# A change to a kernel

A Trainium2 kernel in Tile. Each change is traced through the code before it is run; then its result is given, and at the end why.

## The inputs

From the reference program:

~~~python
D_MODEL = 1024
BATCH = 1
SEQ = 1024
DEPTH = 4
N_MIXERS = 3
EPS = 1e-6
N_A = (DEPTH + 2) // 3
N_B = (DEPTH + 1) // 3
N_C = DEPTH // 3
HG_HEADS = 8
HG_DK = D_MODEL // HG_HEADS
HG_DV = D_MODEL // HG_HEADS
HG_CHUNK = 64
HG_IN = 4 * D_MODEL
SW_HEADS = 16
SW_KV_HEADS = 4
SW_GROUP = SW_HEADS // SW_KV_HEADS
SW_DH = 64
SW_WINDOW = 128
SW_BLOCK = 128
SW_QW = SW_HEADS * SW_DH
SW_KVW = SW_KV_HEADS * SW_DH
SW_IN = 2 * SW_QW + 2 * SW_KVW
ROPE_THETA = 10000.0
POS_OFFSET_MAX = 4096
GD_QK_HEADS = 8
GD_V_HEADS = 16
GD_DK = 128
GD_DV = 128
GD_CONV = 4
GD_CHUNK = 64
GD_QKW = GD_QK_HEADS * GD_DK
GD_VW = GD_V_HEADS * GD_DV
GD_QKV = 2 * GD_QKW + GD_VW
GD_IN = GD_QKV + GD_VW + 2 * GD_V_HEADS
kernel_name = 'hybrid_hgrn2_swa_sink_gdn_interleaved'
~~~

The reference program's inputs, by name, type and shape:

~~~text
x: float32 [1, 1024, 1024]
c: float32 [1, 1024]
positions: int32 [1, 1024]
hgrn_lb: float32 [4, 1024]
ada_w: float32 [4, 1024, 3072]
ada_b: float32 [4, 3072]
norm_g: float32 [4, 1024]
hg_in_w: float32 [2, 1024, 4096]
hg_out_w: float32 [2, 1024, 1024]
hg_onorm: float32 [2, 128]
sw_in_w: float32 [1, 1024, 2560]
sw_out_w: float32 [1, 1024, 1024]
sw_qnorm: float32 [1, 64]
sw_knorm: float32 [1, 64]
sw_sinks: float32 [1, 16]
gd_in_w: float32 [1, 1024, 6176]
gd_out_w: float32 [1, 2048, 1024]
gd_conv_w: float32 [1, 4, 4096]
gd_a_log: float32 [1, 16]
gd_dt_bias: float32 [1, 16]
gd_onorm: float32 [1, 128]
~~~

## The kernel

This version passes the check below. Parts that the changes do not touch are left out, as marked.

~~~python
import math
from contextlib import ExitStack, nullcontext
import numpy as np
import concourse.bass as bass
import concourse.tile as tile
from concourse import mybir
from concourse.masks import make_identity
from concourse._compat import with_exitstack
F32 = mybir.dt.float32
F32R = mybir.dt.float32r
BF16 = mybir.dt.bfloat16
I32 = mybir.dt.int32
U8 = mybir.dt.uint8
AF = mybir.ActivationFunctionType
ALU = mybir.AluOpType
AX = mybir.AxisListType
PSUM = bass.MemoryType.PSUM
P = 128
T = 1024
D = 1024
KT = D // P
HT = 512
NC = HT // P
EPS = 1e-6
RSQRT_MAGIC = float(0x5F3759DF)
RAW, WB = 3, 4
NB = {"n_acc": 1, "n_sq": 2}
GB = {"k": 5, "q": 4, "kt": 4, "v": 4, "tmp": 2, "tb": 4, "of": 2, "f256": 4, "ot": 1}
SB = {"q": 2, "tmp": 4, "qhi": 2, "pth": 2, "sm": 2, "zs": 2, "of": 3}
EO, EW, EV = 60, 150, 300
PRH, PRS, PR = 150, 200, (150, 150)
SPH, SPS = 0.2, 0.4
BURST = 4000
NS = 11, 16, 10
ZL = ((2, 1), (3, 0)), ((3, 1),), ((4, 0),), ((4, 1), (5, 0)), ((5, 1),), ((6, 0),), ((6, 1), (7, 0, 1)), ()
def drain(g):
    for _ in g:
        pass
def chain(*gs):
    for g in gs:
        yield from g
def take(g, n):
    for _ in range(n):
        c = next(g, None)
        if c is None:
            return
        yield c
def weave(tc, *streams):
    live = [[g, tot, b, e - b, b, pr] for g, tot, b, e, pr in streams]
    while live:
        s = min(live, key=lambda x: x[4])
        if s[5]:
            with tc.high_priority(offset=s[5]):
                c = next(s[0], None)
        else:
            c = next(s[0], None)
        if c is None:
            live.remove(s)
        else:
            s[4] += c * s[3] / s[1]
class Trunk:
    def __init__(self, ctx, tc, ins):
        self.ctx, self.tc, self.nc, self.ins = ctx, tc, tc.nc, ins
        pool = lambda name, bufs=1, **k: ctx.enter_context(tc.tile_pool(name=name, bufs=bufs, **k))
        self.const = pool("const")
        self.big = pool("big")
        self.wp = pool("wp")
        self.adap = pool("adap")
        self.sm = pool("sm")
        self.ps = pool("ps", space=PSUM)
        self.np_, self.pb, self.pw, self.pe = 0, 3, 0, 0
        self.dram = pool("dram", space=bass.MemoryType.DRAM)
        self.xd = self.dram.tile([D, T], F32, name="xd")
        self.od = [self.dram.tile([D * (1 + n), T], F32, name=f"od{n}") for n in range(2)]
        self.pd = self.dram.tile([D, T], F32, name="pd")
        self.zd = self.dram.tile([2 * D, T], F32, name="zd")
# ... lines 77 to 80 left out
    def hslot(self, name):
        return self.big.tile([P, KT, HT], F32R, name=name, tag="h", bufs=4)
    def xslot(self, name, dt=F32):
        return self.big.tile([P, KT, HT], dt, name=name, tag="x", bufs=2)
    def open_x(self, hf):
        self.x[hf] = self.xslot(f"x{hf}")
    def early(self, g, pe=0, eo=EO, ew=EW):
        self.pw, self.pe = ew, pe
        with self.tc.high_priority(offset=eo):
            drain(g)
        self.pw = self.pe = 0
    def open_norm(self):
        self.nst = ExitStack()
        self.np = self.nst.enter_context(self.tc.tile_pool(name="np", bufs=1, reuse_waits="tile", side="right"))
    def spill_x(self, hf):
        sl = slice(hf * HT, (hf + 1) * HT)
        self.nc.sync.dma_start(self.xd.rearrange("(k p) t -> p k t", p=P)[:, :, sl], self.x[hf])
    def fill_x(self, hf):
        self.open_x(hf)
        self.due |= {(hf, j) for j in range(KT)}
    def block(self, hf, j):
        return self.x[hf][:, j, :], self.xd[j * P:(j + 1) * P, hf * HT:(hf + 1) * HT]
    def keep_x(self, hf, j):
        if self.more:
            x, d = self.block(hf, j)
            self.nc.gpsimd.dma_start(d, x)
    def burst(self):
        return self.tc.high_priority(offset=BURST)
    def tied(self, mms):
        with self.burst():
            first = mms[0]()
            with self.tc.issue_after(first.ins):
                for m in mms[1:]:
                    m()
    def psum(self, tag, name, bufs):
        return self.ps.tile([P, HT], F32, name=name, tag=tag, bufs=bufs)
    def proj_ps(self, name):
        self.np_ = (self.np_ + 1) % self.pb
        return self.psum("ta" if self.np_ == 2 else "proj", name, 1 if self.np_ == 2 else 2)
    def rsqrt(self, x, n, tag, pool=None):
        nc, pool = self.nc, pool or self.sm
        y = pool.tile([P, n], F32, name="rs_y", tag=tag + "y", bufs=2)
        t = pool.tile([P, n], F32, name="rs_t", tag=tag + "t", bufs=2)
        nc.vector.tensor_scalar(y.bitcast(I32), x.bitcast(I32), -0.5, RSQRT_MAGIC, ALU.mult, ALU.add)
        for _ in range(3):
            nc.vector.scalar_tensor_tensor(t, y, -0.5, x, ALU.mult, ALU.mult)
            nc.vector.tensor_tensor(t, t, y, ALU.mult)
            nc.vector.scalar_tensor_tensor(y, t, 1.5, y, ALU.add, ALU.mult)
        return y
    def load_w(self, src, scale=None, pool=None):
        nc, pool = self.nc, pool or self.wp
        shape = list(src.shape)
        raw = self.wp.tile([P, HT], F32, name="w_raw", tag="raw", bufs=RAW)
        hi = pool.tile([P, HT], F32R, name="w_hi", tag="whi", bufs=WB)
        lo = pool.tile([P, HT], F32R, name="w_lo", tag="wlo", bufs=WB)
        raw, hi, lo = (x[:, :math.prod(shape[1:])] for x in (raw, hi, lo))
# ... lines 137 to 149 left out
    def load_cols(self, w, c0, scale=None):
        return [self.load_w(w[:, a:min(a + 4, w.shape[1]), c0:c0 + P], scale) for a in range(0, w.shape[1], 4)]
    def load_tm(self, w, c0):
        return [self.load_w(w[:, 2 * a:2 * a + 2, c0:c0 + 256]) for a in range(4)]
    def load_wide(self, w, c0, pool):
        return [self.load_w(w[:, k, c0:c0 + HT], None, (None, pool)[k % 2]) for k in range(KT)]
    def preload(self, w, cols):
        w = w.rearrange("(k p) n -> p k n", p=P)
        self.pre.update((c0, self.load_cols(w, c0)) for c0 in cols)
    def mm3(self, out, a, b, start, stop):
        mm = self.nc.tensor.matmul
        mm(out, a[0], b[0], start=start, stop=False)
        mm(out, a[0], b[1], start=False, stop=False)
        mm(out, a[1], b[0], start=False, stop=stop)
    def setup(self, tmp):
        nc, const, ins = self.nc, self.const, self.ins
        self.ident = const.tile([P, P], F32, name="ident")
        make_identity(nc, self.ident)
        self.ones = const.tile([P, P], F32, name="ones")
        nc.vector.memset(self.ones, 1.0)
        self.mod = const.tile([P, 4, 24], F32, name="mod")
        rows = tmp.tile([96, P], F32, name="rows")
# ... lines 172 to 176 left out
        brows = tmp.tile([96, P], F32, name="brows")
        nc.sync.dma_start(brows, ins["ada_b"].rearrange("l (k p) -> (l k) p", p=P))
        self.par = const.tile([P, 96], F32, name="par")
# ... lines 180 to 183 left out
        self.adab = const.tile([P, 96], F32, name="adab")
        nc.vector.tensor_copy(self.adab, pt[:, 128:224])
        self.cT = self.par[:, 64:72]
        self.gcol = const.tile([P, 4, 8], F32, name="gcol")
        lb = self.par[:, 32:64].rearrange("p (l k) -> p l k", l=4)
        m = tmp.tile([P, 8], F32, name="lb_m")
        e = tmp.tile([P, 4, 8], F32, name="lb_e")
        s = tmp.tile([P, 8], F32, name="lb_s")
# ... lines 192 to 203 left out
        self.lb = const.tile([P, 8], F32, name="lb")
# ... lines 205 to 208 left out
        self.omlb = const.tile([P, 8], F32, name="omlb")
        nc.vector.tensor_scalar(self.omlb, self.lb, -1.0, 1.0, ALU.mult, ALU.add)
    def conv_taps(self, sp):
        nc = self.nc
        rows = sp.tile([P, P], F32, name="taps_in")
        nc.sync.dma_start(rows, self.ins["gd_conv_w"][0].rearrange("j (c p) -> (j c) p", p=P))
        pt = self.psum("tr", "taps_ps", 1)
        nc.tensor.transpose(pt[:, :P], rows, self.ident)
        self.taps = self.const.tile([P, P], F32, name="taps")
        nc.vector.tensor_copy(self.taps, pt[:, :P])
    def level_masks(self):
        nc, const = self.nc, self.const
        si, ti, a, b = (self.np.tile([P, P], I32, name=f"lm{n}") for n in range(4))
# ... lines 222 to 224 left out
        lmask = const.tile([P, 7 * 64], U8, name="lmask")
        self.eye32 = const.tile([P, P], F32, name="eye32")
# ... lines 227 to 240 left out
    def fetch_x(self, hf, xts):
        x = self.ins["x"].rearrange("o t d -> (o t) d")
        for c in range(NC):
            self.nc.sync.dma_start(xts[c], x[(hf * NC + c) * P:(hf * NC + c + 1) * P, :])
    def load_x(self, sp, hf, xts, sq):
        nc = self.nc
        self.open_x(hf)
        ssq = sp.tile([P, NC], F32, name=f"x_ssq{hf}")
# ... lines 249 to 275 left out
    def rope_tables(self, sp):
        nc, ins = self.nc, self.ins
        tmp = lambda name: sp.tile([P, 8, 32], F32, name="rope_" + name, tag="rope_" + name, bufs=1)
        pi = sp.tile([8, P], I32, name="pos_i", tag="pos_i", bufs=1)
        pf = sp.tile([8, P], F32, name="pos_f", tag="pos_f", bufs=1)
# ... lines 281 to 284 left out
        pos = sp.tile([P, 8], F32, name="pos", tag="pos", bufs=1)
        nc.vector.tensor_copy(pos, pt[:, :8])
        invf = sp.tile([P, 32], F32, name="invf", tag="invf", bufs=1)
# ... lines 288 to 316 left out
        for nm, sc in (("sw_qnorm", 0.125), ("sw_knorm", 1.0)):
            g = sp.tile([P, 64], F32, name="g_" + nm, tag="g", bufs=1)
# ... lines 319 to 322 left out
            self.rope.append(self.dram.tile([P, 1024], F32, name="rope_" + nm))
# ... lines 324 to 334 left out
    def ada_load(self, i, part):
        w = self.ins["ada_w"][i].rearrange("(k p) n -> p k n", p=P)
        wk = self.hslot("ada_w0").bitcast(F32)
        for g in range(2):
            self.nc.sync.dma_start(wk[:, 4 * g:4 * g + 4, :], w[:, 4 * g:4 * g + 4, part * HT:(part + 1) * HT])
        return wk
# ... lines 341 to 354 left out
    def ada_step(self, acc, w, k):
        c = self.cT[:, k:k + 1]
        if k == 0:
            self.nc.vector.tensor_scalar(acc, w, c, None, ALU.mult)
        else:
            self.step = self.nc.vector.scalar_tensor_tensor(acc, w, c, acc, ALU.mult, ALU.add)
    def ada(self, i, parts):
# ... lines 362 to 364 left out
        red = self.adap.tile([P, 3, 16], F32, name="ada_red", tag="red", bufs=1)[:, :p1 - p0]
        for part in parts:
            acc = self.adap.tile([P, HT], F32, name="ada_acc", tag="acc", bufs=1)
            for k in range(KT):
                wt = self.wp.tile([P, HT], F32, name="ada_w", tag="raw", bufs=RAW)
# ... lines 370 to 372 left out
            at = self.wp.tile([P, HT], F32, name="ada_t", tag="raw", bufs=RAW)
# ... lines 374 to 385 left out
    def ada_cols(self, i, part, acc):
        nc = self.nc
        pm = self.psum("tr", "ada_ps", 1)
        for j in range(4):
            nc.tensor.matmul(pm[:, j:j + 1], acc[:, j * P:(j + 1) * P], self.ones[:acc.shape[0], 0:1], start=True, stop=True)
        c0 = part * 4
        nc.vector.tensor_tensor(self.mod[:, i, c0:c0 + 4], pm[:, 0:4], self.adab[:, i * 24 + c0:i * 24 + c0 + 4], ALU.add)
        if part in (2, 3):
            self.scales(i, c0 - 8, 4)
    def scales(self, i, g0, n):
        g = self.par[:, i * 8 + g0:i * 8 + g0 + n]
        self.nc.vector.scalar_tensor_tensor(self.gcol[:, i, g0:g0 + n], self.mod[:, i, 8 + g0:8 + g0 + n], 1.0, g, ALU.add, ALU.mult)
    def shift(self, i, k):
        return self.mod[:, i, k:k + 1]
    def gate(self, i, k):
        return self.mod[:, i, 16 + k:17 + k]
    def norm_stats(self, hf, ssq=None):
        nc = self.nc
        x = self.x[hf]
        tmp = lambda name: self.np.tile([P, HT], F32, name=name, tag=name, bufs=NB[name])
        ms = self.sm.tile([P, NC], F32, name="n_ms", tag="n_ms", bufs=2)
# ... lines 407 to 426 left out
    def norm_apply(self, i, hf, rb):
        nc = self.nc
        x = self.x[hf]
        self.hhi[hf], self.hlo[hf] = self.hslot("hhi"), self.hslot("hlo")
        hhi, hlo = self.hhi[hf], self.hlo[hf]
        for k in range(KT):
            t = self.psum("lev", "n_t", 2) if hf else self.np.tile([P, HT], F32, name="n_t", tag="n_sq", bufs=NB["n_sq"])
            G, S = self.gcol[:, i, k:k + 1], self.shift(i, k)
            nc.vector.scalar_tensor_tensor(t, x[:, k, :], G, rb, ALU.mult, ALU.mult)
            self.piece = nc.scalar.activation(hhi[:, k, :], t, AF.Identity, bias=S)
            nc.vector.scalar_tensor_tensor(hlo[:, k, :], t, S, hhi[:, k, :].bitcast(F32), ALU.add, ALU.subtract)
            yield 1
    def turns(self):
        t, self.turn = self.turn, None
        if t:
            t()
    def proj_fm(self, w, c0, evac, halves=(0, 1)):
        w = self.pre.pop(c0, None) or self.load_cols(w, c0)
        for hf in halves:
# ... lines 446 to 456 left out
            self.tc.cur_priority = n + self.pe
    def rest(self, i, w_out, ks, os, hf, scale=None):
        ws = [[self.load_w(w_out[k * P:(k + 1) * P, a * HT:(a + 1) * HT], scale) for a in range(2)] for k in ks]
        for j in range(KT):
            ps = self.proj_ps("out_ps")
            for n, (w, o) in enumerate(zip(ws, os)):
                a = [x[:, (j % 4) * P:(j % 4 + 1) * P] for x in w[j // 4]]
                self.mm3(ps, a, o, n == 0, n == len(ws) - 1)
                yield 650
            xj = self.x[hf][:, j, :]
            self.nc.vector.scalar_tensor_tensor(xj, ps, self.gate(i, j), xj, ALU.mult, ALU.add)
            self.keep_x(hf, j)
    def gdn(self, i, side):
# ... lines 470 to 472 left out
        gp = st.enter_context(self.tc.tile_pool(name="gdn", bufs=1, reuse_waits="tile"))
        U, H, C = 8, 16, 8
        bufs = GB
        def tl(tag, dt=F32):
            return gp.tile([P, HT], dt, name=f"gd_{tag}", tag=tag, bufs=bufs[tag])
        def small(name, n=H * C, bufs=1):
            return gp.tile([P, n], F32, name="gd_" + name, tag="gd_" + name, bufs=bufs)
        wab = gp.tile([P, 2 * KT, 64], F32R, name="gd_wab", tag="blk", bufs=1)[:, :KT, :]
        raw = self.wp.tile([P, HT], F32, name="w_raw", tag="raw", bufs=RAW)[:, :KT * 32].rearrange("p (k n) -> p k n", k=KT)
# ... lines 482 to 485 left out
        cmask = gp.tile([P, P], F32, name="gd_cmask")
# ... lines 487 to 489 left out
        ddr = self.dram.tile([H, T], F32, name="dd")
        def decays():
            ab = tl("tmp")
            abT = gp.tile([P, T], F32, name="gd_abT", tag="blk", bufs=1)[:64]
# ... lines 494 to 551 left out
        Z = gp.tile([P, 16, 64], F32, name="gd_Z")
        nc.gpsimd.memset(Z, 0.0)
        def conv(dd, hf, ps, ct, out):
            xs = gp.tile([P, HT + 3], F32, name="gd_xs", tag="xs", bufs=2)
# ... lines 556 to 563 left out
            if hf == 0:
                dd["halo", ct] = gp.tile([P, 3], F32, name="gd_halo", tag="halo", bufs=3)
# ... lines 566 to 575 left out
        def trans(x, name):
            pt = self.psum("tr", name, 1)
            for c in range(NC):
                cs = slice(c * P, (c + 1) * P)
                nc.tensor.transpose(pt[:, cs], x[:, cs], self.ident)
            return pt
        def sumsq(dd, pt, c0):
            sq = tl("tb")
            for c in range(NC):
                cs = slice(c * P, (c + 1) * P)
                nc.scalar.activation(sq[:, cs], pt[:, cs], AF.Square, accum_out=dd["ms"][:, c0 + c:c0 + c + 1])
        def proj_kq(u, dd, halves=((0, 1),)):
            if not dd:
                dd.update(k=[0, 0], q=[0, 0], kt=[0, 0], v={})
                dd["ms"] = gp.tile([P, 2 * C], F32, name="gd_ms", tag="ms", bufs=2)
            def ev_k(hf, ps):
                dd["k"][hf] = tl("k")
                conv(dd, hf, ps, 8 + u, dd["k"][hf])
                def turn():
                    pt = trans(dd["k"][hf], "ktr_ps")
                    dd["kt"][hf] = tl("kt")
                    nc.scalar.copy(dd["kt"][hf], pt)
                    sumsq(dd, pt, hf * NC)
                return turn
            def ev_q(hf, ps):
                dd["q"][hf] = tl("q")
                conv(dd, hf, ps, u, dd["q"][hf])
                return lambda: sumsq(dd, trans(dd["q"][hf], "qtr_ps"), C + hf * NC)
# ... lines 604 to 610 left out
            t8 = lambda name, n=C: gp.tile([P, n], F32, name="gd_" + name, tag=name, bufs=2 if name in ("r2", "gn") else 3)
# ... lines 612 to 625 left out
        def proj_v(u, dd):
            for a in range(2):
                def ev(hf, ps, a=a):
                    vT = tl("tb")
                    conv(dd, hf, ps, 16 + 2 * u + a, vT)
                    def turn():
                        pt = trans(vT, "vtr_ps")
                        v = dd["v"][a, hf] = tl("v")
                        for c in range(NC):
                            cs = slice(c * P, (c + 1) * P)
                            nc.scalar.activation(v[:, cs], pt[:, cs], AF.Copy, scale=dd["ir"][:, hf * NC + c:hf * NC + c + 1])
                    return turn
                yield from self.proj_fm(w_in, 2 * D + (2 * u + a) * P, ev)
            self.turns()
        def proj_z(u, dd, halves=(0, 1)):
            for a in range(2):
                def ev(hf, ps):
                    th = tl("tb")
                    nc.scalar.activation(th, ps, AF.Tanh, scale=0.5)
                    nc.vector.scalar_tensor_tensor(th, th, 1.0, ps, ALU.add, ALU.mult)
                    nc.sync.dma_start(place(self.zd, 2 * u + a, hf), th)
                yield from self.proj_fm(w_in, 4 * D + (2 * u + a) * P, ev, halves)
        def inverse(u, dd):
# ... lines 649 to 651 left out
            ab_ = self.dram.tile([64, 1024], F32, name="ablk", tag="ablk", bufs=2)
            tb_ = self.dram.tile([P, HT], F32, name="tblk", tag="tblk", bufs=2)
# ... lines 654 to 681 left out
            A = gp.tile([P, 1024], F32, name="gd_A", tag="blk", bufs=1)
            Tb = gp.tile([P, HT], F32, name="gd_Tb", tag="Tb", bufs=1)
# ... lines 684 to 700 left out
            Tc = gp.tile([P, 16, 32], F32, name="gd_Tc", tag="Tc", bufs=1)
# ... lines 702 to 706 left out
            Uc = gp.tile([P, 16, 32], F32, name="gd_Uc", tag="Uc", bufs=1)
            nc.vector.transpose(Uc.rearrange("p g i -> p (g i)"), Tc.rearrange("p g i -> p (g i)"))
            yield 4000
            R = [slice(b * 32, b * 32 + 32) for b in range(4)]
# ... lines 711 to 713 left out
            N = 16
# ... lines 715 to 749 left out
        def finish(u, dd, hf, ot, ms):
            sc = dd["sc"][:, hf * NC:(hf + 1) * NC]
            f = gp.tile([P, 2, NC], F32, name="gd_f", tag="f", bufs=2)
            s2 = gp.tile([P, NC], F32, name="gd_s2", tag="s2", bufs=2)
# ... lines 754 to 767 left out
        def scan(u, dd):
            S = None
            f256 = lambda name: gp.tile([P, 256], F32, name="gd_" + name, tag="f256", bufs=bufs["f256"])
            hd = [slice(a * P, (a + 1) * P) for a in range(2)]
            for n in range(C):
                hf, c = n // NC, n % NC
                if c == 0:
                    ot = gp.tile([P, NC, 256], F32, name="gd_ot", tag="ot", bufs=bufs["ot"])
                    ms = gp.tile([P, 2, NC], F32, name="gd_oms", tag="oms", bufs=2)
# ... lines 777 to 795 left out
                if n < C - 1:
                    pS = self.psum("ta", "S_ps", 1)
                    nc.tensor.matmul(pS[:, 0:256], dd["kt"][hf][:, cs], ws, start=True, stop=True)
                    Sn = gp.tile([P, 256], F32, name="gd_S", tag="S", bufs=2)
# ... lines 800 to 804 left out
                    S = Sn
# ... lines 806 to 817 left out
                if c == NC - 1:
                    yield from finish(u, dd, hf, ot, ms)
        w_out, od, on = ins["gd_out_w"][0], self.od[1], self.par[:, 74:75]
        ds = [dict() for _ in range(U)]
        self.parts = 4
        self.early(chain(proj_kq(0, ds[0], ((0,),)), proj_z(1, ds[1], (0,)), proj_z(2, ds[2], (0,))), EV)
        drain(self.last)
        decays()
        drain(proj_kq(0, ds[0], ((1,),)))
        weave(self.tc, (inverse(0, ds[0]), 28000, 0, 0.8, 100),
              (chain(proj_z(0, ds[0], (1,)), proj_v(0, ds[0]), proj_z(1, ds[1], (1,)), proj_kq(1, ds[1])), 62400, 0, 1, 0))
        self.pb = 2
        for u in range(U):
            cs = [proj_z(x, ds[x], hv) for x, *hv in ZL[u]]
            tot = 10400 * sum(len(z) - 1 for z in ZL[u])
            if u + 2 < U:
                cs.append(proj_kq(u + 2, ds[u + 2]))
                tot += 20800
            if u + 1 < U:
                cs.append(proj_v(u + 1, ds[u + 1]))
                tot += 20800
            st_ = [(scan(u, ds[u]), 18000, 0, 1, PR[0])]
            if u + 1 < U:
                st_.append((inverse(u + 1, ds[u + 1]), 28000, 0, 1, PR[1]))
            else:
                self.fill_x(0)
                cs += [self.out_load(od, 0, KT, 0, gp, "tmp", 2, (self.zd, "tb", bufs["tb"])), self.out_mm(i, w_out, 0, KT, 0, on), self.out_load(od, 0, KT, 1, gp, "tmp", 2, (self.zd, "tb", bufs["tb"]))]
                tot += 41600
            weave(self.tc, *st_, (chain(*cs), tot, 0, 1, 0), (take(side, NS[2]), NS[2], 0, 1, 0))
        drain(side)
        st.close()
        st = ExitStack()
        tp = st.enter_context(self.tc.tile_pool(name="gdo", bufs=1, reuse_waits="tile"))
        self.fill_x(1)
        yield chain(self.out_mm(i, w_out, 0, KT, 1, on), self.out_load(od, KT, KT, 0, tp, "o_in", 3, (self.zd, "o_z", 3)),
                    self.out_mm(i, w_out, KT, KT, 0, on, True), self.out_load(od, KT, KT, 1, tp, "o_in", 3, (self.zd, "o_z", 3)))
        yield self.out_mm(i, w_out, KT, KT, 1, on, True)
        st.close()
        self.pb = 3
    def hgrn2(self, i, side):
        j = i // 3
        w_in = self.ins["hg_in_w"][j].rearrange("(k p) n -> p k n", p=P)
        w_out, od, on = self.ins["hg_out_w"][j], self.od[0], self.par[:, 72 + j:73 + j]
        st = ExitStack()
        mp = st.enter_context(self.tc.tile_pool(name=f"hg{i}", bufs=1, reuse_waits="tile"))
        nc = self.nc
        H, HA, NG = 8, 7, 4 * NC
        bufs = {"X": 1, "q": 3, "f": 2, "kg": 3, "qf": 3, "tmp": 3, "zs": 4, "kht": 1, "k0": 2}
        def tl(tag, dt=F32):
            return mp.tile([P, HT], dt, name=f"hg_{tag}", tag=tag, bufs=bufs[tag])
        def proj(h, d, parts, halves=(0, 1)):
            def ev_q(hf, ps):
                sg = tl("tmp")
                nc.scalar.activation(sg, ps, AF.Sigmoid)
                d["q", hf] = mp.tile([P, NG, 48], F32, name="hg_q", tag="q", bufs=bufs["q"])
                gr = lambda x: x.rearrange("p (g t) -> p g t", g=NG)
                nc.vector.tensor_tensor(d["q", hf][:, :, :32], gr(ps), gr(sg), ALU.mult)
            def ev_f(hf, ps):
                f, kg, qf, k0 = tl("f"), tl("kg"), tl("qf"), tl("k0")
                nc.scalar.activation(f, ps, AF.Sigmoid)
                nc.scalar.activation(k0, ps, AF.Sigmoid, scale=-1.0)
                if i:
                    om, lb = self.omlb[:, h:h + 1], self.lb[:, h:h + 1]
                    nc.vector.tensor_scalar(f, f, om, lb, ALU.mult, ALU.add)
                    nc.vector.tensor_scalar(k0, k0, om, None, ALU.mult)
                f2, k2, g2 = (x.rearrange("p (n b) -> p n b", b=2) for x in (f, k0, kg))
                nc.scalar.copy(g2[:, :, 1], k2[:, :, 1])
                nc.vector.tensor_tensor(g2[:, :, 0], k2[:, :, 0], f2[:, :, 1], ALU.mult)
                q = d["q", hf]
                qv = q[:, :, :32].rearrange("p g (n b) -> p g n b", b=2)
                fv, wv = (x.rearrange("p (g n b) -> p g n b", g=NG, b=2) for x in (f, qf))
                nc.vector.tensor_tensor(q[:, :, 32:], qv[:, :, :, 1], fv[:, :, :, 1], ALU.mult)
                nc.vector.tensor_tensor(wv[:, :, :, 0], qv[:, :, :, 0], fv[:, :, :, 0], ALU.mult)
                nc.vector.tensor_tensor(wv[:, :, :, 1], q[:, :, 32:], fv[:, :, :, 0], ALU.mult)
                d["f", hf], d["kg", hf], d["qf", hf], d["k0", hf] = f, kg, qf, k0
            def ev_z(hf, ps):
                sg = tl("tmp")
                nc.scalar.activation(sg, ps, AF.Sigmoid)
                d["zs", hf] = tl("zs")
                nc.vector.tensor_tensor(d["zs", hf], ps, sg, ALU.mult)
            for p in parts:
                yield from self.proj_fm(w_in, "qfvz".index(p) * D + h * P, {"q": ev_q, "f": ev_f, "z": ev_z}[p], halves)
        ats = [mp.tile([P, NC, P], F32, name=f"hg_at{n}") for n in range(2)]
        for t in ats:
            nc.gpsimd.memset(t, 0.0)
        tl("zs"), tl("kht"), mp.tile([P, NC * 7 * 32], F32, name="hg_X", tag="hg_X", bufs=bufs["X"])
        vs, v7 = [None, None], [mp.tile([P, NC, P], F32, name=f"hg_v7{n}") for n in range(2)]
        def proj_v(m):
            def ev(tt, ps):
                hf, c = divmod(tt, NC)
                if vs[hf] is None:
                    vs[hf] = self.xslot("hg_v").rearrange("p (c a) n -> p c (a n)", a=2)
                n = HT - m * P
                nc.scalar.copy(vs[hf][:, c, m * HT:m * HT + n], ps[:, :n])
                if m:
                    nc.scalar.copy(v7[hf][:, c, :], ps[:, n:])
            yield from self.proj_wide(self.load_wide(w_in, 2 * D + m * HT, mp), ev, range(2 * NC))
        value = lambda h, hf: v7[hf] if h == H - 1 else vs[hf][:, :, h * P:(h + 1) * P]
        v4 = lambda x, o: x.rearrange(f"p ({o} r) -> p c b r", c=NC, b=4)
        pend = []
        def gate():
            h, hf, z = pend.pop()
            rows = (slice(h * P, (h + 1) * P), slice(hf * HT, (hf + 1) * HT))
            t = tl("tmp")
            nc.sync.dma_start(t, self.pd[rows])
            nc.vector.tensor_tensor(v4(z, "c b"), v4(t, "b c"), v4(z, "c b"), ALU.mult)
            nc.sync.dma_start(od[rows], z)
        def mix(h, d, halves=(0, 1)):
            S = d.get("S")
            for hf in halves:
                q, f, kg, qf = (d[x, hf] for x in ("q", "f", "kg", "qf"))
                v = value(h, hf)
                k0 = d["k0", hf]
                at = ats[hf]
                A = mp.tile([P, P], F32, name="hg_A", tag="hg_A", bufs=2)
                def products(*xks):
                    pl = self.psum("lev", "lev_ps", 2)[:, :192 * len(xks)].rearrange("p (n t) -> p n t", t=192)
                    def mm(n, c, g):
                        (x, k), gs = xks[n], slice(g * 32, (g + 1) * 32)
                        return nc.tensor.matmul(pl[gs, n, c * 48:(c + 1) * 48], k[:, c * P + g * 32:c * P + (g + 1) * 32], x[:, 4 * c + g, :], start=True, stop=True)
                    self.tied([lambda n=n, c=c, g=g: mm(n, c, g) for n in range(len(xks)) for c in range(NC) for g in range(4)])
                    return pl
                fv = f.rearrange("p (n b) -> p n b", b=2)
                F = mp.tile([P, HT // 2], F32, name="hg_F", tag="hg_F", bufs=2)
                nc.vector.tensor_tensor(F, fv[:, :, 0], fv[:, :, 1], ALU.mult)
                for l in (1, 3, 5):
                    j = 1 << l
                    nq = HT // (4 * j)
                    qv, kv = (x.rearrange("p (n b j) -> p n b j", b=4, j=j) for x in (qf, kg))
                    Fv = F.rearrange("p (n b) -> p n b", b=4)
                    bc = lambda b0, b1, w: Fv[:, :, b0:b1, None].to_broadcast([P, nq, w, j])
                    nx = 7 if j == 32 else 6
                    X = mp.tile([P, NC * 7 * 32], F32, name="hg_X", tag="hg_X", bufs=bufs["X"])[:, :nq * nx * j]
# ... lines 951 to 954 left out
                    if j < 32:
                        xg = X.rearrange("p (g t) -> p g t", g=NG)
                        pl = products((xg, kg), (q, k0)) if l == 1 else products((xg, kg))
                        if l == 1:
                            pv = pl[:, 1].rearrange("p (c t) -> p c t", c=NC)
# ... lines 960 to 967 left out
                    else:
                        for g in range(4):
                            gs = slice(g * 32, (g + 1) * 32)
                            nc.scalar.copy(at[gs, :, gs], A[gs].rearrange("p (c t) -> p c t", c=NC))
                        pl = self.psum("lev", "lev_ps", 2).rearrange("p (c b t) -> p c b t", c=NC, t=32)
                        def mm(c, k, g, x, b):
                            return nc.tensor.matmul(pl[g * 32:(g + 1) * 32, c, b], kg[:, c * P + k * 32:c * P + (k + 1) * 32], xv[:, c, x, :], start=True, stop=True)
                        self.tied([lambda c=c, m=m: mm(c, *m) for c in range(NC) for m in (
                            (0, 3, slice(6, 7), slice(3, 4)), (0, 0, slice(0, 4, 3), slice(1, 3)),
                            (1, 1, slice(1, 5, 3), slice(2, 4)), (2, 2, slice(2, 3), slice(3, 4)))])
# ... lines 978 to 987 left out
                    Fn = mp.tile([P, nq], F32, name="hg_F", tag=f"hg_F{l}", bufs=2)
                    nc.vector.tensor_tensor(Fn, Fv[:, :, 0], Fv[:, :, 1], ALU.mult)
                    F = Fn
                    yield 1
                pt = self.psum("tr", "kh_ps", 1)
                for c in range(NC):
                    cs = slice(c * P, (c + 1) * P)
                    nc.tensor.transpose(pt[:, cs], kg[:, cs], self.ident)
                yield 436
                kht = tl("kht")
                nc.scalar.copy(kht, pt)
                po = self.psum("o", "o_ps", 1)
                ssq = mp.tile([P, NC], F32, name="hg_ssq", tag="hg_ssq", bufs=2)
                on = tl("tmp")
                for c in range(NC):
                    cs = slice(c * P, (c + 1) * P)
                    if S is not None:
                        nc.tensor.matmul(po[:, cs], qf[:, cs], S, start=True, stop=False)
                    nc.tensor.matmul(po[:, cs], at[:, c, :], v[:, c, :], start=S is None, stop=True)
                    yield 436
                    if not (hf == 1 and c == NC - 1):
                        pS = self.psum("s", "s_ps", 1)
                        nc.tensor.matmul(pS[:, :P], kht[:, cs], v[:, c, :], start=True, stop=True)
                        Sn = mp.tile([P, P], F32, name="hg_S", tag="hg_S", bufs=2)
# ... lines 1012 to 1015 left out
                        S = Sn
                        yield 218
                    nc.scalar.activation(on[:, cs], po[:, cs], AF.Square, accum_out=ssq[:, c:c + 1])
                ms = mp.tile([P, NC], F32, name="hg_ms", tag="hg_ms", bufs=2)
                nc.vector.tensor_scalar(ms, ssq, 1.0 / P, EPS, ALU.mult, ALU.add)
                r = self.rsqrt(ms, NC, "hg", mp)
                if h < HA:
                    nc.vector.tensor_tensor(v4(on, "b c"), v4(po, "c b"), r[:, :, None, None].to_broadcast([P, NC, 4, 32]), ALU.mult)
                    ob = tl("tmp")
                    nc.vector.transpose(ob, on)
                    dst = self.pd[h * P:(h + 1) * P, hf * HT:(hf + 1) * HT].rearrange("(b q) (a t) -> a q b t", b=4, a=4)
                    for a in range(4):
                        nc.sync.dma_start(dst[a], ob[a * 32:(a + 1) * 32].rearrange("q (b t) -> q b t", b=4))
                    pend.append((h, hf, d["zs", hf]))
                else:
                    nc.vector.tensor_tensor(on.rearrange("p (c t) -> p c t", c=NC), po.rearrange("p (c t) -> p c t", c=NC), r[:, :, None].to_broadcast([P, NC, P]), ALU.mult)
                    pt = self.psum("tr", "ot_ps", 1)
                    for c in range(NC):
                        cs = slice(c * P, (c + 1) * P)
                        nc.tensor.transpose(pt[:, cs], on[:, cs], self.ident)
                    yield 436
                    of = tl("tmp")
                    nc.vector.tensor_tensor(of, pt, d["zs", hf], ALU.mult)
                    ohi, olo = tl("f", F32R), tl("f", F32R)
                    nc.scalar.copy(ohi, of)
                    nc.vector.tensor_tensor(olo, of, ohi.bitcast(F32), ALU.subtract)
                    d["o", hf] = (ohi, olo)
                d["S"] = S
                yield 1
        ds = [dict() for _ in range(H)]
        drain(self.last)
        gv = proj_v(0)
        if i == 0:
            for g, at, n, ew in ((proj(0, ds[0], "qf", (0,)), self.start[0], 80, EW), (take(gv, 16), self.start[1], 0, 50)):
                self.early(g, eo=self.tc.cur_priority - at + n, ew=ew)
            rst = ExitStack()
            rp = rst.enter_context(self.tc.tile_pool(name="rope", bufs=1, reuse_waits="tile"))
            side = chain(take(side, 18), self.rope_tables(rp), side)
        else:
            self.early(chain(proj(0, ds[0], "qf", (0,)), take(gv, 16)))
        if i == 0:
            self.spill_x(1)
        drain(chain(gv, proj(0, ds[0], "qf", (1,))))
        for h in range(H - 1):
            ns = 18 if h == 0 else NS[0]
            gs = {0: [(0, "z")], 1: [], H - 2: [(h, "z"), (h + 1, "qfz")]}.get(h, [(h, "z")])
            if h < H - 2:
                gs.append((h + 1, "qfz" if h == 0 else "qf"))
            g, tot = chain(*[proj(x, ds[x], p) for x, p in gs]), 10400 * sum(len(p) for _, p in gs)
            if h == 1:
                g, tot = chain(g, proj_v(1)), tot + 41600
            weave(self.tc, (mix(h, ds[h]), 16000, 0, 1, PRH), (g, tot, 0, 1, 0), (take(side, ns), ns, 0, 1, 0))
        drain(side)
        if i == 0:
            rst.close()
        for hf in range(2):
            self.fill_x(hf)
        for hf in range(2):
            a = self.out_mm(i, w_out, 0, HA, hf, on)
            if hf == 0:
                a = chain(self.out_load(od, 0, HA, 0, mp, "tmp", bufs["tmp"]), a, self.out_load(od, 0, HA, 1, mp, "tmp", bufs["tmp"]))
            weave(self.tc, (mix(H - 1, ds[H - 1], (hf,)), 9250, 0, SPH, PRH), (a, HA * 5200, 0, 1, 0))
            yield self.rest(i, w_out, range(HA, H), [ds[h]["o", hf] for h in range(HA, H)], hf, on)
        st.close()
    def proj_tm(self, ws, evac, tps=range(4)):
        for tp in tps:
            ps = self.proj_ps("projt_ps")
            for t2 in range(2):
                tt = 2 * tp + t2
                hf, ts = tt // 4, slice((tt % 4) * P, (tt % 4 + 1) * P)
                for k in range(KT):
                    w = ws[k // 2]
                    self.mm3(ps[:, t2 * 256:(t2 + 1) * 256], (self.hhi[hf][:, k, ts], self.hlo[hf][:, k, ts]),
                             (w[0][:, k % 2, :], w[1][:, k % 2, :]), k == 0, k == KT - 1)
                    if k % 4 == 3:
                        yield 1300
            evac(tp, ps)
    def proj_wide(self, ws, evac, tts):
        for tt in tts:
            ps = self.proj_ps("projw_ps")
            hf, ts = tt // 4, slice((tt % 4) * P, (tt % 4 + 1) * P)
            for k in range(KT):
                self.mm3(ps, (self.hhi[hf][:, k, ts], self.hlo[hf][:, k, ts]), ws[k], k == 0, k == KT - 1)
                if k % 2:
                    yield 1300
            evac(tt, ps)
    def out_load(self, od, k0, nk, hf, pool, tag, nb, gates=None):
        nc = self.nc
        sl = slice(hf * HT, (hf + 1) * HT)
        hi, lo = self.oo[k0, hf] = self.hslot("o_hi"), self.hslot("o_lo")
        for k in range(nk):
            t = pool.tile([P, HT], F32, name="o_in", tag=tag, bufs=nb)
            nc.gpsimd.dma_start(t, od[(k0 + k) * P:(k0 + k + 1) * P, sl])
            if gates:
                zd, ztag, znb = gates
                z = pool.tile([P, HT], F32, name="o_z", tag=ztag, bufs=znb)
                nc.gpsimd.dma_start(z, zd[(k0 + k) * P:(k0 + k + 1) * P, sl])
                v4 = lambda x, o: x.rearrange(f"p ({o} r) -> p c a r", c=NC, a=4)
                nc.vector.tensor_tensor(v4(z, "c a"), v4(t, "a c"), v4(z, "c a"), ALU.mult)
                t = z
            nc.scalar.copy(hi[:, k, :], t)
            nc.vector.tensor_tensor(lo[:, k, :], t, hi[:, k, :].bitcast(F32), ALU.subtract)
            yield 1
    def out_mm(self, i, w_out, k0, nk, hf, scale=None, last=False):
        hi, lo = self.oo[k0, hf]
        wo = w_out.rearrange("(k p) n -> p k n", p=P)[:, k0:k0 + nk, :]
        for j in range(KT):
            ps = self.proj_ps("outp_ps")
            w = self.load_cols(wo, j * P, scale)
            if (hf, j) in self.due:
                self.due.remove((hf, j))
                self.nc.sync.dma_start(*self.block(hf, j))
            for k in range(nk):
                a = [x[:, k % 4, :] for x in w[k // 4]]
                self.mm3(ps, a, (hi[:, k, :], lo[:, k, :]), k == 0, k == nk - 1)
                yield 650
            xj = self.x[hf][:, j, :]
            self.nc.vector.scalar_tensor_tensor(xj, ps, self.gate(i, j), xj, ALU.mult, ALU.add)
            if last:
                self.keep_x(hf, j)
    def swa(self, i, side):
# ... lines 1137 to 1139 left out
        sp = st.enter_context(self.tc.tile_pool(name="swa", bufs=1, reuse_waits="tile"))
        G = 4
        bufs = SB
        def tl(tag, dt=F32, n=HT):
            return sp.tile([P, n], dt, name=f"sw_{tag}", tag=tag, bufs=bufs[tag])
        tabs = [sp.tile([P, 1024], F32, name="rq"), tl("sm", n=1024)]
# ... lines 1146 to 1148 left out
        sink = sp.tile([P, 16], F32, name="sink", tag="sink", bufs=1)
        nc.sync.dma_start(sink, ins["sw_sinks"].to_broadcast([P, 16]))
        band, identb = sp.tile([P, 256], BF16, name="band"), sp.tile([P, P], BF16, name="identb")
# ... lines 1152 to 1158 left out
        k3 = sp.tile([P, T], F32R, name="kst3")
        kst = [k012[:, g, :] for g in range(3)] + [k3]
        v = sp.tile([P, 8, 256], F32, name="v")
        qls = [sp.tile([P, HT], F32R, name=f"sw_qlo{n}") for n in range(2)]
        for t in qls:
            nc.gpsimd.memset(t[64:].bitcast(F32), 0.0)
        def rotate(tp, ps, cg, sg, out=None):
            p4 = ps.rearrange("p (t h d) -> p t h d", t=2, h=4)
            a, b = tl("tmp"), tl("tmp")
            a4, b4 = (x.rearrange("p (t h d) -> p t h d", t=2, h=4) for x in (a, b))
            bc = lambda tb, s: tb[:, 2 * tp:2 * tp + 2, None, s].to_broadcast([P, 2, 4, s.stop - s.start])
            nc.vector.tensor_tensor(a4, p4, bc(cg, slice(0, 64)), ALU.mult)
            nc.vector.tensor_tensor(b4[:, :, :, 0:32], p4[:, :, :, 32:64], bc(sg, slice(0, 32)), ALU.mult)
            nc.vector.tensor_tensor(b4[:, :, :, 32:64], p4[:, :, :, 0:32], bc(sg, slice(32, 64)), ALU.mult)
            out = a if out is None else out
            nc.vector.tensor_tensor(out, a, b, ALU.add)
            return out
        def sumsq(ps, out):
            sq = tl("tmp")
            nc.scalar.activation(sq, ps, AF.Square)
            nc.vector.tensor_reduce(out, sq.rearrange("p (a d) -> p a d", d=64), AX.X, ALU.add)
        ks = {}
        def ev_k(tp, ps):
            if tp % 2 == 0:
                ks["ms"] = sp.tile([P, 16], F32, name="k_ms", tag="k_ms", bufs=1)
# ... lines 1184 to 1202 left out
        def ev_v(tp, ps):
            v2 = slice(2 * tp, 2 * tp + 2)
            p3 = ps.rearrange("p (t n) -> p t n", t=2)
            nc.scalar.copy(v[:, v2, :], p3)
        def proj_q(g, d, tps=range(4)):
            def ev_q(tp, ps):
                hf = tp // 2
                if tp % 2 == 0:
                    d["q"][hf] = tl("q", n=4 * 256)
                    d["ms"] = sp.tile([P, 16], F32, name="q_ms", tag="q_ms", bufs=2)
                sumsq(ps, d["ms"][:, (tp % 2) * 8:(tp % 2) * 8 + 8])
                rotate(tp, ps, cgq, sgq, d["q"][hf][:, (tp % 2) * HT:(tp % 2 + 1) * HT])
                if tp % 2 == 1:
                    nc.vector.tensor_scalar(d["ms"], d["ms"], 1.0 / 64, EPS, ALU.mult, ALU.add)
                    d["rq"][hf] = self.rsqrt(d["ms"], 16, "q", sp)
            yield from self.proj_tm(self.load_tm(w_in, g * 256), ev_q, tps)
        def proj_z(g, d):
            for m in range(2):
                def ev_z(hf, ps):
                    th = tl("tmp")
                    nc.scalar.activation(th, ps, AF.Tanh, scale=0.5)
                    if m == 0:
                        d["zs"][hf] = tl("zs", n=2 * HT).rearrange("p (m t) -> p m t", m=2)
                    nc.vector.scalar_tensor_tensor(d["zs"][hf][:, m, :], th, 1.0, ps, ALU.add, ALU.mult)
                c0 = 1536 + g * 256 + m * P
                yield from self.proj_fm(w_in, c0, ev_z)
        def mix(g, d, halves=(0, 1)):
            vg = v[:, :, g * 64:(g + 1) * 64]
            sk = sink[:, 4 * g:4 * g + 4]
            for n in range(4 * halves[0], 4 * halves[-1] + 4):
# ... lines 1233 to 1246 left out
                st_ = sp.tile([P, 4, 4], F32, name="sw_st", tag="sw_st", bufs=3)
# ... lines 1248 to 1274 left out
                for b in range(nkb):
# ... lines 1276 to 1281 left out
                    p4s.append(ph.rearrange("p (m a t) -> p m a t", m=2, a=2))
                self.tied([lambda b=b, a=a: nc.tensor.matmul(po[a * 64:(a + 1) * 64], vg[:, n + 1 - nkb + b, :], p4s[b][:, :, a, :], start=b == nkb - 1, stop=b == 0)
                           for b in reversed(range(nkb)) for a in range(2)])
                yield 860 * nkb
# ... lines 1286 to 1289 left out
                if nn == 3 and g == G - 1:
                    ohi, olo = tl("of", F32R, 2 * HT), tl("of", F32R, 2 * HT)
                    flat = of.rearrange("p m t -> p (m t)")
                    nc.scalar.copy(ohi, flat)
                    nc.vector.tensor_tensor(olo, flat, ohi.bitcast(F32), ALU.subtract)
                    d["o", hf] = [(ohi[:, m * HT:(m + 1) * HT], olo[:, m * HT:(m + 1) * HT]) for m in range(2)]
                elif nn == 3:
                    odv = self.od[0][2 * g * P:2 * (g + 1) * P, hf * HT:(hf + 1) * HT].rearrange("(m p) t -> p m t", p=P)
                    nc.sync.dma_start(odv, of)
                yield 1
        def proj_v(hf):
            return self.proj_tm(self.load_tm(w_in, 1280), ev_v, (2 * hf, 2 * hf + 1))
        ds = [dict(q=[None, None], zs=[None, None], rq=[None, None]) for _ in range(G)]
        drain(self.last)
        self.early(chain(proj_v(0), proj_q(0, ds[0], (0, 1))))
        drain(proj_v(1))
        drain(self.proj_tm(self.load_tm(w_in, 1024), ev_k))
        drain(chain(proj_z(0, ds[0]), proj_q(0, ds[0], (2, 3))))
        w_out, od = ins["sw_out_w"][0], self.od[0]
        for g in range(G - 1):
            weave(self.tc, (mix(g, ds[g]), 28000, 0, 1, PRS), (chain(proj_q(g + 1, ds[g + 1]), proj_z(g + 1, ds[g + 1])), 42000, 0, 1, 0), (take(side, NS[1]), NS[1], 0, 1, 0))
        drain(side)
        KA = 2 * (G - 1)
        for hf in range(2):
            self.fill_x(hf)
        for hf in range(2):
            a = self.out_mm(i, w_out, 0, KA, hf)
            if hf == 0:
                a = chain(self.out_load(od, 0, KA, 0, sp, "tmp", SB["tmp"]), a, self.out_load(od, 0, KA, 1, sp, "tmp", SB["tmp"]))
            weave(self.tc, (mix(G - 1, ds[G - 1], (hf,)), 14000, 0, SPS, PRS), (a, KA * 5200, 0, 1, 0))
            yield self.rest(i, w_out, range(KA, KT), ds[G - 1]["o", hf], hf)
        st.close()
@with_exitstack
def trunk(ctx: ExitStack, tc: tile.TileContext, x, c, positions, hgrn_lb, ada_w, ada_b, norm_g,
# ... lines 1324 to 1331 left out
    with tc.tile_pool(name="start", bufs=1, reuse_waits="tile") as sp:
        k.setup(sp)
        x1 = [sp.tile([P, D], F32, name="x_in", tag="x_in1", bufs=NC) for _ in range(NC)]
        sq = sp.tile([P, D], F32, name="x_sq")
        x0 = [sp.tile([P, D], F32, name="x_in", tag="x_in0", bufs=NC) for _ in range(NC)]
        k.fetch_x(0, x0)
        ada = []
        for part, bank, col in ((2, ("lev", "ada_row", 2), 0), (0, None, D), (3, ("s", "ada_row", 1), None), (1, None, None)):
            acc = sp.tile([P, HT], F32, name="ada_acc", tag="acc", bufs=3)
# ... lines 1341 to 1345 left out
        for n in range(2):
            gs = [k.ada_first(*x) for x in ada[2 * n:2 * n + 2]]
            for g in gs:
                next(g)
            k.step = k.step if n else None
# ... lines 1351 to 1373 left out
        for hf, t in enumerate(body):
# ... lines 1375 to 1386 left out
_INS = ["x", "c", "positions", "hgrn_lb", "ada_w", "ada_b", "norm_g", "hg_in_w", "hg_out_w", "hg_onorm", "sw_in_w",
        "sw_out_w", "sw_qnorm", "sw_knorm", "sw_sinks", "gd_in_w", "gd_out_w", "gd_conv_w", "gd_a_log", "gd_dt_bias",
        "gd_onorm"]
_OUTS = [((1, 1024, 1024), "float32")]
def kernel(**inputs):
# ... lines 1392 to 1398 left out
    for name in _INS:
        a = _np.ascontiguousarray(inputs[name])
        arrays[f"in_{name}_dram"] = a
        args.append(nc.dram_tensor(f"in_{name}_dram", a.shape, _mybir.dt.from_np(a.dtype), kind="ExternalInput").ap())
    for n, (shape, dtype) in enumerate(_OUTS):
        dt = _mybir.dt.from_np(_np.dtype(dtype))
        args.append(nc.dram_tensor(f"out_{n}_dram", shape, dt, kind="ExternalOutput").ap())
# ... lines 1406 to 1410 left out
~~~

## The check

Each version is built for the chip and then run in the instruction-level simulator with its race detector on. The run must end, and the outputs must be finite and agree with the reference within bounds. A version can fail by a data race, a semaphore race, a deadlock, NaN or inf, wrong values, a read of memory that it has not written, or a refusal by the build. The simulator fills memory that was never written with NaN and refuses most reads of bytes that still belong to an earlier tile. Tile gives a tile its slot at its first write; tiles of one tag take their slots in the order in which the code first writes them, while other ready work may be reordered; a deadlock over slots is found when the kernel is built. The race detector takes semaphore waits and drains, with what follows from them, as order. Queue order serves between TensorE's matmuls and transposes, except in the row-tile case below; on another engine it does not order a compute instruction's write after an earlier compute instruction's read, whatever the distance. It also counts as data races, when nothing orders them, two engines on one PSUM bank and 32-partition quadrant, reads included; two matmuls from different row tiles of one tiling mode into one bank and quadrant; and two Pool instructions in which different Q7 cores both read or both write the same 16 partitions, the cores being counted from each operand's start partition. A wait on an engine's compute instruction covers its earlier compute instructions. Most reads of SBUF or PSUM bytes last written under another tensor's name are refused, padding included.

## Change 1, to the kernel above

~~~diff
--- before.py
+++ after.py
@@ -1036,7 +1036,7 @@
                     yield 436
                     of = tl("tmp")
                     nc.vector.tensor_tensor(of, pt, d["zs", hf], ALU.mult)
-                    ohi, olo = tl("f", F32R), tl("f", F32R)
+                    ohi, olo = tl("kg", F32R), tl("qf", F32R)
                     nc.scalar.copy(ohi, of)
                     nc.vector.tensor_tensor(olo, of, ohi.bitcast(F32), ALU.subtract)
                     d["o", hf] = (ohi, olo)
@@ -1058,10 +1058,12 @@
         drain(chain(gv, proj(0, ds[0], "qf", (1,))))
         for h in range(H - 1):
             ns = 18 if h == 0 else NS[0]
-            gs = {0: [(0, "z")], 1: [], H - 2: [(h, "z"), (h + 1, "qfz")]}.get(h, [(h, "z")])
+            gs = {0: [(0, "z")], 1: []}.get(h, [(h, "z")])
             if h < H - 2:
                 gs.append((h + 1, "qfz" if h == 0 else "qf"))
             g, tot = chain(*[proj(x, ds[x], p) for x, p in gs]), 10400 * sum(len(p) for _, p in gs)
+            if h == H - 2:
+                g, tot = chain(g, proj(h + 1, ds[h + 1], "qfz", (0,))), tot + 15600
             if h == 1:
                 g, tot = chain(g, proj_v(1)), tot + 41600
             weave(self.tc, (mix(h, ds[h]), 16000, 0, 1, PRH), (g, tot, 0, 1, 0), (take(side, ns), ns, 0, 1, 0))
@@ -1071,10 +1073,11 @@
         for hf in range(2):
             self.fill_x(hf)
         for hf in range(2):
-            a = self.out_mm(i, w_out, 0, HA, hf, on)
+            a, tot = self.out_mm(i, w_out, 0, HA, hf, on), HA * 5200
             if hf == 0:
-                a = chain(self.out_load(od, 0, HA, 0, mp, "tmp", bufs["tmp"]), a, self.out_load(od, 0, HA, 1, mp, "tmp", bufs["tmp"]))
-            weave(self.tc, (mix(H - 1, ds[H - 1], (hf,)), 9250, 0, SPH, PRH), (a, HA * 5200, 0, 1, 0))
+                load = lambda x: self.out_load(od, 0, HA, x, mp, "tmp", bufs["tmp"])
+                a, tot = chain(load(0), proj(H - 1, ds[H - 1], "qfz", (1,)), a, load(1)), tot + 15600
+            weave(self.tc, (mix(H - 1, ds[H - 1], (hf,)), 9250, 0, SPH, PRH), (a, tot, 0, 1, 0))
             yield self.rest(i, w_out, range(HA, H), [ds[h]["o", hf] for h in range(HA, H)], hf, on)
         st.close()
     def proj_tm(self, ws, evac, tps=range(4)):
~~~

### Trace

1. The hunks, in order.
   - `mix`, last head: `ohi` moves from tag "f" (2 bufs) to "kg" (3), and `olo` from "f" to "qf" (3). Both stay [P, 512] F32R.
   - Head loop: at h = 6, `gs` becomes `[(6, "z")]`, followed by `proj(7, ds[7], "qfz", (0,))`. `tot` drops from 41600 to 10400 + 15600 = 26000.
   - Final weave, hf = 0: the chain is now `load(0)`, `proj(7, "qfz", (1,))`, `out_mm`, `load(1)`, with `tot` = 36400 + 15600 = 52000. For hf = 1 it stays 36400. The names touched are tags q, f, kg, qf, k0, tmp, zs, "h", "raw", "whi"/"wlo", and PSUM "proj"/"ta".

2. Does every dictionary entry exist when `mix` reads it? `mix(7, (0,))` reads q, f, kg, qf and k0 of half 0, all written in the h = 6 weave, which runs every stream to its end. `mix(7, (1,))` starts after the hf = 0 weave has ended, so half 1 is there too. `zs` of (7, 0) comes from h = 6 and `zs` of (7, 1) from the hf = 0 weave. `d["S"]` is stored by the first call and fetched by the second.

3. Pacing at h = 6. `pend.append((h, hf, d["zs", hf]))` for (6, 0) needs the half-0 evacuation of z to have been traced. Taking 5200 per half and part, as the 10400 per part implies, z half 0 lands at 5200/26000 = 0.20 and half 1 at 0.40. Before the change they landed at 0.125 and 0.25; heads 2 to 5 use 5200/31200 = 0.167. The printed yields of a `mix` half are 3 + 436 + 4 × (436 + 218) = 3055, or 3055/16000 = 0.191, slightly under 0.20. So does `mix` reach the append too early?

4. The printed sum is not the whole. The level loop has unprinted lines after both `products` calls and after the last `self.tied`. The stream is budgeted at 16000 for two halves, 8000 each, so about 4950 per half is unaccounted for. The work fits that: level 1 has 32 four-pass matmuls of 48 columns, level 3 has 16, and level 5 has 16 shorter ones, about 5000 ns in the same unit. Some 145 more units before the append put the read after the 0.20 mark. Those yields are in left-out lines, so this stays a residual risk; nothing printed shows a missing key.

5. The h slots. Four slots hold `hhi[0]`, `hlo[0]`, `hhi[1]`, `hlo[1]`. `load(0)` opens `o_hi` and `o_lo`, needing two. The last readers of the half-0 pair are the matmuls of `proj(7, "qfz", (0,))` in the h = 6 weave, traced earlier, so two slots come free. The moved projection reads only the half-1 pair. Could `load(1)` claim that pair first? In `chain(load(0), proj(...), a, load(1))`, `load(1)` runs only after the projection and `out_mm` are traced, and its first writes wait for the last readers of the pair whose slots they take. The projection itself needs nothing from `load(1)`: no cycle.

6. Input slots for the moved projection.
   - f, 2 bufs: f(6,1) and f(7,0) at most are live; f(6,1) was last read for `F` in `mix(6)`, so f(7,1) gets its slot.
   - k0, 2 bufs: k0(6,1) was last read in the level-1 products of `mix(6)`.
   - q, 3 bufs: q(6,1), q(7,0), q(7,1) fit.
   - zs, 4 bufs: with (6,0) gated, (6,1), (7,0), (7,1) fit.
   None of these waits for a tile traced later.

7. `ohi` and `olo` for half 0. Position of `ev_f` for half 1 is about 10400/52000 = 0.20, and `mix` ends by 0.20, part of its yields being in left-out lines, so both orders are counted here. With kg: kg(7,0), kg(7,1), `ohi`(0) are three tiles in three slots, either way round. With qf: qf(7,0), qf(7,1), `olo`(0) likewise. In half 1, `ohi`(1) needs a fourth tile, but kg(7,0) ended with the half-0 transposes and products, long before. `rest` of half 0 frees `ohi`(0) later and nobody needs it sooner. The tiles have equal bytes and are fully written by `nc.scalar.copy(ohi, of)` and the subtract, so no stale bytes are read. Both operands are SBUF except where `pt` was already used; legality is unchanged, and the F32R outputs come from the same instructions.

8. The tmp ring, 3 bufs. In this weave it is shared by `load(0)`, `load(1)`, the projection's `sg`, `mix`'s `on` and `of`, and `gate`'s `t`. Can `on` block `sg`, and `sg` block `on`? `sg` needs only its projection PSUM, and its reader needs a q or zs slot, open by step 6. `on` is read by the transposes into "tr" and needs nothing from the projection. The `t` tiles of `load(0)` and `load(1)` are consumed into h slots, open by step 5. Each holder ends without a later tmp tile.

9. DRAM order on `od`. `load(0)` reads half-0 rows of heads 0 to 6 and sits where it sat before. The `gate` for (6, 1) runs from an unprinted line of `mix`, while `load(1)` is at the chain's end, beyond 0.9 of the weave; `mix` finishes by 0.2. The distance grows rather than shrinks.

10. Weights and PSUM. `self.pre.pop(c0, None)` could return another layer's columns if a preload came first; the generator yields to its caller only after the hf = 0 weave, so the caller cannot insert a preload before this projection within the call. c0 = 896, 1920 and 3968 are then loaded by `load_cols`. Each takes 2 of the 4 "whi" slots and the same of "wlo". `proj_ps` rotates proj, ta, proj and gives each group a PSUM tile of its own, so no two accumulation groups interleave in one bank. Banks total ta 1, proj 2, lev 2, tr 1, o 1, s 1 = 8, unchanged. On a PSUM group, the Trainium skill asks that the first matmul clear the written bits; `mm3` takes `start` from its caller and that path is unchanged.

11. x slots. `fill_x` reuses the slots of `vs`. Head 7 takes its value from `v7`, so `vs` ends with `mix(6)`. The moved projection touches neither.

12. Forecast. No certain fault was found. The riskiest new access is the late read of `hhi[1]`/`hlo[1]`, whose last readers `load(1)` waits for before it takes their slots. Next is the tighter z pacing at h = 6, which rests on yields the 16000 budget implies. A pass is expected.

Verdict before the run: it passes the check (chance of passing: 84 in 100).

### Result

The version passed the check. It also gave the right result on a Trainium2 chip.

## Why change 1 passed

A near version deadlocked:

~~~text
DeadlockException: Deadlock detected!
Tile hg_f_5879 (needed by I-5883, InstActivation from kernel.py::877) is waiting for a slot of tag 'f' of pool 'hg0' (bufs=2); all of that tag's slots are held by hg_f_5863, hg_f_5864.
Tile outp_ps_5967 (needed by I-5981, InstMatmult from kernel.py::161) is waiting for a slot of tag 'ta' of pool 'ps' (bufs=1); all of that tag's slots are held by proj_ps_5820.
Tile w_hi_6113 (needed by I-6116, InstActivation from kernel.py::145) is waiting for a slot of tag 'whi' of pool 'wp' (bufs=4); all of that tag's slots are held by w_hi_5969, w_hi_5975, w_hi_6077, w_hi_6083.
[cut]
~~~

From that version to this one:

~~~diff
--- before.py
+++ after.py
@@ -1037,5 +1037,5 @@
                     of = tl("tmp")
                     nc.vector.tensor_tensor(of, pt, d["zs", hf], ALU.mult)
-                    ohi, olo = tl("f", F32R), tl("f", F32R)
+                    ohi, olo = tl("kg", F32R), tl("qf", F32R)
                     nc.scalar.copy(ohi, of)
                     nc.vector.tensor_tensor(olo, of, ohi.bitcast(F32), ALU.subtract)
~~~

The easiest break is the slot order in the `hf = 0` weave. There `mix(7, (0,))` makes `ohi` and `olo`, while `proj(H - 1, ds[H - 1], "qfz", (1,))` still has to write f for half 1. Their last readers are in `self.rest(...)`, yielded after the weave, and only those free `ohi` and `olo`.

In the near version both came from tag "f". The message shows that ring of 2 held by `hg_f_5863` and `hg_f_5864`, whose adjacent numbers fit `tl("f", F32R), tl("f", F32R)`. `hg_f_5879` waits at the first Sigmoid of `ev_f`. Its unevacuated PSUM, likely `proj_ps_5820`, keeps "ta" from `outp_ps_5967`. `out_mm` then stalls, the "whi" weights stay held, and `rest`, queued behind them, likely cannot run to free the pair. The full cycle is cut from the message.

`ohi, olo = tl("kg", F32R), tl("qf", F32R)` breaks this. Each ring has 3 slots and needs the tiles of (7,0), (7,1) and one output, in either order. `ohi(1)` and `olo(1)` then take slots whose half-0 input is finished. The deciding rule comes from the check's text and the message: tiles of one tag take slots in written order. The kernel before the change could use "f" because both f tiles of head 7 were written in the h = 6 weave.

The trace in hindsight. The forecast was right. Step 7 decided it: it allowed either order of half-1 evacuation and half-0 output, and counted three tiles in three slots of kg and of qf. It did not say what two outputs in "f" would have done; the near run shows that.

Step 4 is false where it calls the level-5 matmuls "16 shorter ones": 8 have 32 columns and 8 have 64, against 48 at the other levels, so the mean is 48.

Steps 3 and 4 rested on left-out yields of `proj_fm` and `mix`; the pass settles that no `zs` entry was missing. It also settles that this build found no slot cycle, the doubt of steps 5, 6 and 8. Step 9 rested on the unprinted call of `gate`.

To carry over. When a projection is moved into a weave beside the stage that makes outputs held until after that weave, count each shared tag with the outputs written first, and check that the late input still finds a slot.
